# A change to a kernel

A Trainium2 kernel in Tile for eight cores. Each change is traced through the code before it is run; then its result is given, and at the end why.

## The inputs

From the reference program:

~~~python
D_MODEL = 1024
BATCH = 1
SEQ = 1024
DEPTH = 1
CHUNK = 64
D_PLE = 256
N_MIXERS = 4
D_GROUP = D_MODEL // N_MIXERS
D_MIX = N_MIXERS * D_GROUP
HEAD_DIM = 64
N_GROUP_HEADS = D_GROUP // HEAD_DIM
GMLP_BLOCK = 128
DN_CONV = 4
RW_DECAY_LORA = 64
RW_AAA_LORA = 64
RW_GATE_LORA = 128
RW_LNX_EPS = 64e-5
CONF_CONV = 31
D_FF = 256 * round(8 * D_MODEL / (3 * 256))
FFN_CONV = 3
NORM_EPS = 1e-6
LN_EPS = 1e-5
A_COLS = 2 * D_GROUP
B_COLS = 4 * D_GROUP + 2 * N_GROUP_HEADS
C_COLS = 3 * D_GROUP + RW_DECAY_LORA + RW_AAA_LORA + RW_GATE_LORA
D_COLS = 2 * D_GROUP
D_IN = A_COLS + B_COLS + C_COLS + D_COLS
kernel_name = 'hybrid_parallel_group_streaming_encoder'
_first_inputs = setup_float32
_narrow_inputs = setup_float32
~~~

The reference program's inputs, by name, type and shape, before any split over the cores:

~~~text
x: bfloat16 [1, 1024, 1024]
p: bfloat16 [1, 1, 1024, 256]
norm_mix_g: bfloat16 [1, 1024]
w_in: bfloat16 [1, 1024, 3080]
gmlp_v_g: bfloat16 [1, 256]
gmlp_v_b: bfloat16 [1, 256]
gmlp_w_s: bfloat16 [1, 4, 128, 128]
gmlp_b_s: bfloat16 [1, 4, 128]
dn_conv_w: bfloat16 [1, 4, 768]
dn_a_log: bfloat16 [1, 4]
dn_dt_bias: bfloat16 [1, 4]
dn_o_g: bfloat16 [1, 64]
rw_mu: bfloat16 [1, 1024]
rw_w0: bfloat16 [1, 256]
rw_w2: bfloat16 [1, 64, 256]
rw_a0: bfloat16 [1, 256]
rw_a2: bfloat16 [1, 64, 256]
rw_g2: bfloat16 [1, 128, 256]
rw_k_k: bfloat16 [1, 256]
rw_k_a: bfloat16 [1, 256]
rw_r_k: bfloat16 [1, 4, 64]
rw_lnx_g: bfloat16 [1, 256]
rw_lnx_b: bfloat16 [1, 256]
cf_conv_w: bfloat16 [1, 31, 256]
cf_conv_b: bfloat16 [1, 256]
cf_ln_g: bfloat16 [1, 256]
cf_ln_b: bfloat16 [1, 256]
w_out: bfloat16 [1, 1024, 1024]
norm_ffn_g: bfloat16 [1, 1024]
w_ffn_gate: bfloat16 [1, 1024, 2816]
w_ffn_up: bfloat16 [1, 1024, 2816]
ffn_conv_w: bfloat16 [1, 3, 2816]
w_ffn_down: bfloat16 [1, 2816, 1024]
norm_ple_g: bfloat16 [1, 1024]
w_ple_gate: bfloat16 [1, 1024, 1024]
w_ple_proj: bfloat16 [1, 256, 1024]
final_norm_g: bfloat16 [1024]
~~~

## The kernel

This version passes the check below. Parts that the changes do not touch are left out, as marked.

~~~python
from concourse import mybir
import concourse.bass as bass
from concourse.libnrt import PhysicalAddress, get_dma_mask_from_physical, logical_to_physical_core_id
F32 = mybir.dt.float32
BF = mybir.dt.bfloat16
U16 = mybir.dt.uint16
I32 = mybir.dt.int32
ALU = mybir.AluOpType
AF = mybir.ActivationFunctionType
GROUPS = [list(range(8))]
SHARD = ("core_a", "core_b", "hbm")
MUL, ADD, SUB, MAX = ALU.mult, ALU.add, ALU.subtract, ALU.max
def input_shard_spec():
    return {"p": (None, None, SHARD, None)}
def kernel(tc, ins, outs):
    nc = tc.nc
    V, A, G, T, SY = nc.vector, nc.scalar, nc.gpsimd, nc.tensor, nc.sync
    I = {k: v[tuple(slice(None) for _ in v.shape)] for k, v in ins.items()}
    pid = nc.partition_id()
    CA, CB, CC, CD = 0, 512, 1544, 2568
    with tc.sbuf_pool(name="res", bufs=1) as res, tc.psum_pool(name="ps", bufs=8) as psp:
        def sb(name, shape, dt=BF, pool=None, **kw):
            return (pool or res).tile(shape, dt, name=name, tag=kw.pop("tag", name), **kw)
        NB = {"R": 2, "D": 2, "F": 2, "P": 2}
        rot = [0]
        def ps(shape=(128, 512), dt=F32, g=None):
            if g is None:
                g = "RDFPRDFP"[rot[0] % 8]
                rot[0] += 1
            return psp.tile(list(shape), dt, name="ps" + g, tag="ps" + g, bufs=NB[g])
        def mm(out, lhsT, rhs, start=True, stop=True):
            T.matmul(out, lhsT, rhs, start=start, stop=stop)
        def bc(ap, n):
            return ap.unsqueeze(2).broadcast_to([ap.shape[0], ap.shape[1], n])
        def bc1(ap, n):
            return ap.unsqueeze(1).broadcast_to([ap.shape[0], n, ap.shape[1]])
        def tt(eng, out, a, b, op):
            eng.tensor_tensor(out=out, in0=a, in1=b, op=op)
        def ts(out, a, s1, s2, op0, op1=None, eng=None):
            kw = dict(op1=op1) if op1 is not None else {}
            (eng or V).tensor_scalar(out=out, in0=a, scalar1=s1, scalar2=s2, op0=op0, **kw)
        def stt(out, a, s, b, op0, op1):
            V.scalar_tensor_tensor(out=out, in0=a, scalar=s, in1=b, op0=op0, op1=op1)
        def after(ins):
            return tc.issue_after(ins)
        def last():
            return nc.cur_bb.bb.instructions[-1]
        v2 = lambda a: a.rearrange("p (a t) -> p a t", t=128)
        v4 = lambda a: a.rearrange("p (h c) -> p h c", h=4)
        wCA = sb("wCA", [128, 8, 1024], tag="CA")
        wBD = sb("wBD", [128, 8, 2056], tag="BD")
        wup = sb("wup", [128, 8, 2816], tag="U")
        wout = sb("wout", [128, 8, 1024], tag="D")
        def wcol(k, c0, n):
            if c0 < CB:
                return wBD[:, k, 1544 + c0:1544 + c0 + n]
            if c0 < CC:
                return wBD[:, k, c0 - CB:c0 - CB + n]
            if c0 < CD:
                return wCA[:, k, c0 - CC:c0 - CC + n]
            return wBD[:, k, 1032 + c0 - CD:1032 + c0 - CD + n]
# ... lines 62 to 64 left out
        fr = fr_cm.__enter__()
        def fb(name, shape, dt=BF, **kw):
            return sb(name, shape, dt, pool=fr, **kw)
        xh = fb("xh", [32, 1024], tag="c2c")
        r0 = sb("r0", [16, 128])
        r1 = sb("r1", [30, 128])
        r1b = sb("r1b", [22, 128])
        r2 = sb("r2", [128, 128])
        dtb = sb("dtb", [128, 12])
        w2_sb = sb("w2_sb", [64, 256])
        wa2 = sb("wa2", [128, 256])
        wg2 = sb("wg2", [128, 256])
        w0row = sb("w0row", [1, 256])
        cbrow = sb("cbrow", [1, 256])
        gb = sb("gb", [128, 6, 256])
        ogb = sb("ogb", [128, 64])
        wsr = sb("wsr", [128, 4, 128])
        f128 = lambda a: a.rearrange("(r c) -> r c", c=128)
        winv = I["w_in"][0].rearrange("(k p) n -> p k n", p=128)
        def ld_(eng, dst, src):
            eng.dma_start(out=dst, in_=src)
        def wload(c0, c1, w_, d0):
            for kk in (0, 4):
                ld_(SY, w_[:, kk:kk + 4, d0:d0 + c1 - c0], winv[:, kk:kk + 4, c0:c1])
        rows24 = lambda a: a.rearrange("k (r c) -> (k r) c", c=128)
        ident = sb("ident", [128, 128])
        V.memset(ident[:], 1.0)
        G.affine_select(out=ident[:], in_=ident[:], pattern=[[1, 128]], compare_op=ALU.is_equal, fill=0.0,
                        base=0, channel_multiplier=-1)
        ld_(G, r0[0:8, :], f128(I["norm_mix_g"][0]))
# ... lines 95 to 115 left out
        ld_(SY, wg2[:], I["rw_g2"][0])
        ld_(SY, r1b[0:2, :], I["rw_r_k"][0].rearrange("(a b) c -> a (b c)", b=2))
        ld_(SY, r1b[2:6, :], I["gmlp_b_s"][0])
        ld_(SY, r1b[6:14, :], f128(I["norm_ffn_g"][0]))
        ld_(SY, r1b[14:22, :], f128(I["norm_ple_g"][0]))
        ld_(SY, cbrow[:], I["cf_conv_b"])
        wload(CA, CA + 512, wBD, 1544)
        for j, n_ in enumerate(("rw_lnx_g", "rw_lnx_b", "cf_ln_g", "cf_ln_b", "gmlp_v_g", "gmlp_v_b")):
            ld_(SY, gb[:, j, :], I[n_].broadcast_to([128, 256]))
        ld_(SY, ogb[:], I["dn_o_g"].broadcast_to([128, 64]))
        ld_(SY, wsr[:], I["gmlp_w_s"][0].rearrange("h i j -> i h j"))
# ... lines 127 to 133 left out
        def warm(n, w_, m):
            pz = ps(g="F")
            for _ in range(n):
                mm(pz[:, 0:128], w_, m)
        warm(50, ident[:], ident[:])
        V.memset(dtb[:, 0:4], 0.0)
        mhalf = sb("mhalf", [128, 4], F32)
# ... lines 141 to 150 left out
        hsel = sb("hsel", [128, 2])
# ... lines 152 to 154 left out
        identp = sb("identp", [128, 64])
        V.tensor_copy(identp[0:64, :], ident[0:64, 0:64])
        V.tensor_copy(identp[64:128, :], ident[64:128, 64:128])
        def tri(t, op, st, cm, val=1.0, fill=0.0, base=0):
            V.memset(t, val)
            G.affine_select(out=t, in_=t, pattern=[[st, 128]], compare_op=op, fill=fill, base=base, channel_multiplier=cm)
# ... lines 161 to 177 left out
        def rsqrt(dst, src, n, np_=128):
            tt(G, dst, src, mhalf[0:np_, 0:n], ALU.pow)
# ... lines 180 to 182 left out
        def rstd_of(srcs, np_=128, log=True, half=False):
# ... lines 184 to 188 left out
            for n, s in enumerate(srcs):
                j = sb("sqj", [128, 512], BF)
                A.activation(j[0:np_, 0:s.shape[1]], s, AF.Square, scale=(2.0 if half else 1.0) / 32, accum_out=q[:, n:n + 1])
                if n == m - 2:
                    if m == 3:
# ... lines 194 to 196 left out
            if log:
                A.activation(q[:, 4:5], q[:, m - 1:m], AF.Ln, bias=q[:, m - 2:m - 1])
                A.activation(q[:, 3:4], q[:, 4:5], AF.Exp, scale=-0.5)
            else:
                tt(V, q[:, 4:5], q[:, m - 2:m - 1], q[:, m - 1:m], ADD)
                rsqrt(q[:, 3:4], q[:, 4:5], 1, np_)
            return q[:, 3:4]
        cv0 = sb("cv0", [128, 16], F32)
        pt = ps((128, 1024), BF, g="F")
        T.transpose(pt[:, 0:16], r0[:, :], ident[0:16, 0:16])
        V.tensor_copy(cv0[:], pt[:, 0:16])
        omu = sb("omu", [128, 8], F32)
# ... lines 209 to 216 left out
        V.bn_aggr(bah[:, 0:2], bnh[:])
        stt(bah[:, 2:3], bah[:, 0:1], bah[:, 0:1], bah[:, 1:2], MUL, ADD)
        A.activation(bah[:, 2:3], bah[:, 2:3], AF.Ln, bias=eps6[0:32, 0:1])
        A.activation(bah[:, 3:4], bah[:, 2:3], AF.Exp, scale=-0.5)
        rsh = bah[:, 3:4]
        xs = fb("xs", [128, 1024], tag="c2b")
        xsh = fb("xsh", [32, 1024], tag="c2a")
        ts(xs[:, 0:512], x_sb[:, 0:512], rs, None, MUL)
        A.activation(xs[:, 512:1024], x_sb[:, 512:1024], AF.Copy, scale=rs)
        pts = [ps((128, 8, 128), BF, g="RD"[n]) for n in range(2)]
        for k in range(8):
            T.transpose(pts[k // 4][:, k % 4, :], xs[:, k * 128:(k + 1) * 128], ident[:])
        tt(V, hnT[:, 0:4, 32:160], pts[0][:, 0:4, :], bc(cv0[:, 0:4], 128), MUL)
        for k in range(4, 8):
            A.activation(hnT[:, k, 32:160], pts[1][:, k - 4, :], AF.Copy, scale=cv0[:, k:k + 1])
        ts(rsh, rsh, flg[0:32], None, MUL)
        ts(xsh[:], xh[:], rsh, None, MUL)
        pt2 = ps((128, 1024), BF, g="F")
        p2v = pt2[:, 0:256].rearrange("p (k t) -> p k t", t=32)
        for k in range(8):
            T.transpose(p2v[:, k, :], xsh[:, k * 128:(k + 1) * 128], ident[0:32, 0:32])
        tt(V, hnT[:, :, 0:32], p2v, bc(cv0[:, 0:8], 32), MUL)
        hn_done = last()
        def proj(out, c0, t0, t1, n=128):
            for k in range(8):
                mm(out, wcol(k, c0, n), hnT[:, k, t0:t1], k == 0, k == 7)
        def projt(out, c0, n):
            for k in range(8):
                mm(out, hnT[:, k, 32:160], wcol(k, c0, n), k == 0, k == 7)
        pba = ps(g="D")
        projt(pba[:, 0:8], CB + 1024, 8)
        sm = fb("sm", [128, 96], F32)
        s4 = lambda i: sm[:, 4 * i:4 * i + 4]
# ... lines 250 to 253 left out
        tt(V, zb, pba[:, 0:8], dtb[:, 0:8], ADD)
        stt(zn, zb, -1.0, zb, MUL, ALU.min)
        A.activation(ze, zn, AF.Exp)
        A.activation(ea, dtb[:, 8:12], AF.Exp)
        A.activation(ex, ze[:, 4:8], AF.Ln, bias=1.0)
        with tc.issue_after(nc.cur_bb.bb.instructions[-1]):
            A.preload_act_table_set("exp_and_others")
        stt(gg, zb[:, 4:8], 0.0, ex, MAX, ADD)
        stt(gg, gg, -1.0, ea, MUL, MUL)
        stt(be, zb[:, 0:4], 0.0, ze[:, 0:4], ALU.is_ge, MAX)
        ts(tb, ze[:, 0:4], 1.0, None, ADD)
        V.reciprocal(tb, tb)
        tt(V, be, be, tb, MUL)
        cv1 = sb("cv1", [128, 52], F32)
        pt = ps((128, 1024), BF, g="F")
        T.transpose(pt[:, 0:30], r1[:, :], ident[0:30, 0:30])
        V.tensor_copy(cv1[:, 0:30], pt[:, 0:30])
        a0h = sb("a0h", [128, 2], F32)
        ts(a0h[:], cv1[:, 24:26], 0.5, None, MUL)
        kah = sb("kah", [128, 4], F32)
        ts(kah[:, 0:2], cv1[:, 28:30], 0.5, None, MUL)
        ts(kah[:, 2:4], cv1[:, 28:30], -0.5, 1.0, MUL, ADD)
        kks = sb("kks", [128, 2], F32)
        ts(kks[:], cv1[:, 26:28], 1.0 / 256, None, MUL)
        def diag(out, cols):
            n = out.shape[1]
            G.affine_select(out=out, in_=bc(cols, 128), pattern=[[0, n], [1, 128]], compare_op=ALU.is_equal, fill=0.0,
                            base=0, channel_multiplier=-1)
        dgd = fb("dgd", [128, 24, 128])
        diag(dgd[:], cv1[:, 0:24])
        Pm = fb("Pm", [128, 8, 128])
        order = [6, 7, 4, 5, 2, 3, 0, 1]
        def pgroup(g0, g="R"):
            gi = order[g0:g0 + 2]
            pz = ps(g=g)
            pv = pz[:, 0:258].rearrange("p (a t) -> p a t", t=129)
            for j, i in enumerate(gi):
                proj(pv[:, j, :], CC + i * 128, 31, 160)
            def mix(j):
                i = gi[j]
                tm = fb("tm%d" % (i % 2), [128, 128], F32)
                A.activation(tm[:], pv[:, j, 1:129], AF.Identity, scale=omu[:, i:i + 1])
                stt(Pm[:, i, :], pv[:, j, 0:128], cv0[:, 8 + i:9 + i], tm[:], MUL, ADD)
            mix(0)
            if g0 == 0:
                A.activation(txw[:], Pm[0:64, 6, :], AF.Tanh)
                with after(last()):
                    mix(1)
            else:
# ... lines 303 to 308 left out
        thw = fb("thw", [128, 256], F32, tag="t0")
        A.activation(thw[:], pw[:, 0:256], AF.Tanh, scale=0.5)
        ld = fb("ld", [128, 256])
        hE = 0.5 * 0.6065306597126334
# ... lines 313 to 318 left out
        A.activation(Ep[:], pc[:], AF.Exp)
        Em = fb("Em", [128, 2, 128], F32, tag="t1")
        A.activation(Em[:], pc[:, :, 0:128], AF.Exp, scale=-1.0)
        eC = fb("eC", [128, 2, 1], F32)
        A.activation(eC[:], pc[:, :, 128:129], AF.Exp, scale=-1.0)
        pG = ps(g="F")
        gh = fb("gh", [128, 2, 4])
# ... lines 326 to 343 left out
        pa = ps(g="F")
        tha = fb("tha", [128, 2, 128], F32, tag="t2")
        for j in range(2):
            mm(pa[:, j * 128:(j + 1) * 128], wa2[64:128, j * 128:(j + 1) * 128], Pm[64:128, 6, :])
            A.activation(tha[:, j, :], pa[:, j * 128:(j + 1) * 128], AF.Tanh, scale=0.5, bias=a0h[:, j:j + 1])
        kk0 = fb("kk0", [128, 2, 128], F32, tag="t3")
        kp = fb("kp", [128, 2, 128], F32, tag="t4")
# ... lines 351 to 353 left out
        sqk = fb("sqk", [128, 2, 128], tag="h0")
        A.activation(sqk[:], kk0[:], AF.Square)
        pk = ps(g="F")
        for j in range(2):
# ... lines 358 to 362 left out
        AR = fb("AR", [128, 2, 256])
        BK = fb("BK", [128, 2, 256])
        stt(AR[:, :, 0:128], kk0[:], -1.0, Ep[:, :, 128:256], MUL, MUL)
        ts(tha[:], tha[:], 0.5, 0.5, MUL, ADD)
        tt(V, kk0[:], kk0[:], tha[:], MUL)
# ... lines 368 to 373 left out
        pGm = ps((128, 4, 128), g="D")
        with after(pc_done):
            mm(pGm[:], ident[:], bc1(negm[:], 4), True, False)
        for h in range(4):
            for q in range(2):
# ... lines 379 to 386 left out
        def dn(g0, g="D"):
            pz = ps(g=g)
            pv = pz[:, 0:262].rearrange("p (a t) -> p a t", t=131)
            for j in range(2):
                proj(pv[:, j, :], CB + (g0 + j) * 128, 29, 160)
            A.copy(zq[:, g0:g0 + 2, :], pv)
            pcv = ps(g=g)
            for j in range(2):
# ... lines 395 to 397 left out
            ths = fb("ths%d" % (g0 // 2 % 2), [128, 256], F32)
            A.activation(ths[:], pcv[:, 0:256], AF.Tanh, scale=0.5)
            stt(qkv[:, g0:g0 + 2, :], v2(ths[:]), 1.0, v2(pcv[:, 0:256]), ADD, MUL)
        dn(2)
        lvm = sb("lvm", [128, 7, 128])
        with after(hn_done):
            io = sb("io", [128, 2, 128], I32)
            G.iota(io[:, 0, :], pattern=[[1, 128]], base=0, channel_multiplier=0)
# ... lines 406 to 415 left out
        sqq = fb("sqq", [128, 4, 128])
        A.activation(sqq[:, 2:4, :], qkv[:, 2:4, :], AF.Square)
        pq = ps(g="F")
        for j in (2, 3):
# ... lines 420 to 423 left out
        V.reciprocal(ck, sk)
        stt(nck, ck, -1.0, be, MUL, MUL)
        ts(ck, nck, -1.0, None, MUL)
        dn(0)
        scr = sb("scr", [128, 11264], tag="CA")
        def sv(o, n):
            return scr[:, o:o + n]
        cv2 = sb("cv2", [128, 128], F32)
        pt = ps((128, 1024), BF, g="F")
        T.transpose(pt[:, 0:128], r2[:, :], ident[:])
        V.tensor_copy(cv2[:], pt[:, 0:128])
        cvh = fb("cvh", [128, 62], F32)
# ... lines 436 to 444 left out
        def newX(li, gi):
            Xs[gi][li] = fb("X%d_%d" % (gi, li), [128, 4, 128], tag="X%d_%s" % (gi, li % 2 if li else "a"))
            G.tensor_copy(Xs[gi][li][:], bc1(ident[:], 4))
        for li in range(3):
            for gi in range(2):
                newX(li, gi)
        TTs = [v4(sv(gi * 512, 512)) for gi in range(2)]
        lvu = lvm[:].bitcast(U16)
        for gi in range(2):
            G.tensor_copy(TTs[gi], bc1(ident[:], 4))
        def half(ap, li, odd):
            b = 1 << li
            return ap.rearrange("p h (q o c) -> p h q o c", o=2, c=b)[:, :, :, odd, :]
        def full(ap, li):
            return ap.rearrange("p (h q c) -> p h q c", h=4, c=1 << li)
        Ts = [Xs[0][0][:], Xs[1][0][:]]
        def level0(gi, at):
            p1 = ps((128, 512), g="RD"[gi])
            for h in range(4):
                mm(p1[:, h * 64:h * 64 + 64].rearrange("p (q c) -> p q c", c=1), at[:, h, :], half(ident[:].unsqueeze(1), 0, 0)[:, 0])
            V.copy_predicated(half(TTs[gi], 0, 1), half(sup[:].bitcast(U16).unsqueeze(1), 0, 1)
                              .broadcast_to([128, 4, 64, 1]), half(at, 0, 1))
            V.copy_predicated(half(Ts[gi], 0, 0), half(lvu[:, 0, :].unsqueeze(1), 0, 0).broadcast_to([128, 4, 64, 1]),
                              full(p1[:, 0:256], 0))
        pAR = {}
        for h in (2, 3, 0, 1):
            o, j = (h % 2) * 64, h // 2
            pA = pAR[h] = ps(g="PR"[h // 2])
            for q in range(2):
                w_ = pA[:, q * 256:(q + 1) * 256]
                mm(w_[0:64], BK[o:o + 64, j, q * 128:q * 128 + 64], AR[o:o + 64, j, :])
                w3 = w_[64:128].rearrange("p (a t) -> p a t", t=128)
                mm(w3[:, :, 64:128], BK[o:o + 64, j, q * 128 + 64:q * 128 + 128],
                   AR[o:o + 64, j, :].rearrange("p (a t) -> p a t", t=128)[:, :, 64:128])
                mm(w3[:, :, 0:64], BK[o:o + 64, j, q * 128 + 64:q * 128 + 128], zz[o:o + 64, :].rearrange("p (a t) -> p a t", t=64))
            A.activation(Rm[:, h, 0:128], pA[:, 0:128], AF.Copy, scale=rn2[:, h:h + 1])
            if h > 1:
                V.copy_predicated(Rm[:, h, 128:512], mk3u, pA[:, 128:512])
        AT0 = Rm[:, :, 0:128]
        level0(0, AT0)
        Dm = fb("Dm", [128, 4, 256], tag="c2b")
        pAs = [ps((128, 2, 256), g="D") for _ in range(2)]
        for j in range(2):
            for hh in range(2):
                o = hh * 64
                mm(pAs[hh][:, j, 0:128], qkv[o:o + 64, 2 + j, :], qkv[o:o + 64, 2 + j, :])
        for j in range(2):
            for hh in range(2):
                o = hh * 64
                mm(pAs[hh][:, j, 128:256], qkv[o:o + 64, 2 + j, :], qkv[o:o + 64, j, :])
        fill_pe = last()
        for h in range(4):
            stt(Dm[:, h, 0:128], pAs[h % 2][:, h // 2, 0:128], nck[:, h:h + 1], Dx[:, h, :], MUL, MUL)
        AT = [AT0, Dm[:, :, 0:128]]
        level0(1, AT[1])
        for hh in range(2):
            dsl = Dx[:].rearrange("p (j b) t -> p j b t", b=2)[:, :, hh, :]
            tt(V, Dm[:].rearrange("p (j b) a -> p j b a", b=2)[:, :, hh, 128:256], pAs[hh][:, :, 128:256], dsl, MUL)
        for h in range(2):
            V.copy_predicated(Rm[:, h, 128:512], mk3u, pAR[h][:, 128:512])
        A.activation(sqq[:, 0:2, :], qkv[:, 0:2, :], AF.Square)
        fill_act = last()
        with after(fill_pe):
            dn(4, "F")
        pq2 = ps(g="F")
        for j in range(2):
            mm(pq2[:, 2 * j:2 * j + 2], sqq[:, j, :], hsel[:])
        ts(epq, pq2[:, 0:4], 4e-6, 64e-6, ADD, MUL)
        rsqrt(rnk, sk, 4)
        stt(nrmk, sk, 0.5, rnk, MUL, MUL)
        rhsR = fb("rhsR", [128, 4, 128])
        tmR = fb("tmR", [128, 3, 256])
        rhsD = fb("rhsD", [128, 4, 128])
        kdD = fb("kdD", [128, 4, 64])
        qd = fb("qd", [128, 2, 128], F32)
        def side():
            pt = ps((128, 8, 128), BF, g="F")
            for j in range(2):
                T.transpose(pt[:, j, :], AR[:, j, 0:128], ident[:])
                T.transpose(pt[:, 2 + j, :], BK[:, j, 0:128], ident[:])
                T.transpose(pt[:, 4 + j, :], BK[:, j, 128:256], ident[:])
                T.transpose(pt[:, 6 + j, :], Pm[:, 4 + j, :], ident[:])
            A.copy(rhsR[:, :, 64:128], pt[:, 0:2, :].rearrange("p a (b c) -> p (a b) c", c=64))
            A.copy(tmR[:], pt[:, 2:8, :].rearrange("p (a b) c -> p a (b c)", a=3))
            pX = ps(g="F")
            for h in range(4):
                mm(pX[:, h * 64:(h + 1) * 64], Rm[:, h, 256:384], tmR[:, 2, h * 64:(h + 1) * 64])
            A.copy(rhsR[:, :, 0:64], v4(pX[:, 0:256]))
            pt = ps((128, 8, 128), BF, g="F")
            for j in range(2):
                T.transpose(pt[:, j, :], qkv[:, 4 + j, :], ident[:])
                T.transpose(pt[:, 2 + j, :], qkv[:, 2 + j, :], ident[:])
            vT = pt[:, 0:2, :].rearrange("p a (b c) -> p (a b) c", c=64)
            kT = pt[:, 2:4, :].rearrange("p a (b c) -> p (a b) c", c=64)
            tt(V, rhsD[:, :, 0:64], vT, bc(nrmk, 64), MUL)
            tt(V, rhsD[:, :, 64:128], kT, bc(eG, 64), MUL)
            tt(V, kdD[:], kT, bc(ekd, 64), MUL)
            tt(V, qd[:], qkv[:, 0:2, :], eGb[:], MUL)
        side()
        pt = ps((128, 1024), BF, g="F")
        T.transpose(pt[:, 0:22], r1b[:, :], ident[0:22, 0:22])
        V.tensor_copy(cv1[:, 30:52], pt[:, 0:22])
        late = fb("late", [128, 3072], tag="dgd")
        o_t = late[:, 0:1024]
        oT = late[:, 1024:2048].rearrange("p (k t) -> p k t", t=128)
        hcf = fb("hcf", [128, 2, 158])
        for j in range(2):
            pz = ps(g="F")
            with after(fill_pe):
                proj(pz[:, 0:158], CD + j * 128, 2, 160)
                proj(pz[:, 256:414], CD + 256 + j * 128, 2, 160)
            thc = fb("thc", [128, 158], F32)
            A.activation(thc[:], pz[:, 256:414], AF.Tanh, scale=0.5)
            stt(hcf[:, j, :], thc[:], 1.0, pz[:, 0:158], ADD, MUL)
        pcf = ps(g="P")
        for j in range(2):
            dst = pcf[:, j * 128:(j + 1) * 128]
            mm(dst, ones_r[:], cbrow[:, j * 128:(j + 1) * 128], True, False)
            for q0, q1, d in taps[j]:
                for q in range(q0, q1):
                    mm(dst, hcf[:, j, q:q + 128], d[:, q - q0, :], False, q == 30)
        def lnorm(out, src, eps, g, b, nm, eng):
            st = fb("st" + nm, [128, 6], F32)
            ag = fb("ag" + nm, [128, 4], F32)
            V.bn_stats(st[:], src)
            V.bn_aggr(ag[:, 0:2], st[:])
            ts(ag[:, 2:3], ag[:, 1:2], eps, None, ADD)
            rsqrt(ag[:, 3:4], ag[:, 2:3], 1)
            ts(out, src, ag[:, 0:1], ag[:, 3:4], SUB, MUL)
            tt(eng, out, out, g, MUL)
            tt(eng, out, out, b, ADD)
        gh2 = late[:, 2048:2560].rearrange("p (a c) -> p a c", a=2)
        with after(fill_act):
            A.activation(gh2, gb[:, 2:4, :], AF.Copy, scale=0.5)
        hc = fb("hc", [128, 256], F32, tag="ths0")
        thh = fb("thh", [128, 256], F32, tag="ths1")
        lnorm(hc[:], pcf[:, 0:256], 1e-5, gh2[:, 0, :], gh2[:, 1, :], "c", V)
        A.activation(thh[:], hc[:], AF.Tanh)
        stt(o_t[:, 768:1024], thh[:], 1.0, hc[:], ADD, MUL)
        pt = ps((128, 8, 128), BF, g="F")
        for h in range(4):
            T.transpose(pt[:, h, :], wsr[:, h, :], ident[:])
        wsT = fb("wsT", [128, 4, 128])
        V.tensor_copy(wsT[:], pt[:, 0:4, :])
        V.memset(wsT[64:128, :, 0:64], 0.0)
        ogh = fb("ogh", [128, 64])
        ts(ogh[:], ogb[:], 0.5, None, MUL)
        sxg = fb("sxg", [128, 128])
        with after(fill_act):
            A.activation(sxg[:], Pm[:, 7, :], AF.Tanh, scale=0.5)
        ts(sxg[:], sxg[:], 0.5, 0.5, MUL, ADD)
        pg = ps(g="F")
        gC = fb("gC", [128, 256], F32)
        mm(pg[:, 0:256], sxg[:], wg2[:])
        A.copy(gC[:], pg[:, 0:256])
        bon = fb("bon", [128, 2, 128], tag="h1")
        for j in range(2):
            stt(bon[:, j, :], Pm[:, j, :], cv1[:, 30 + j:31 + j], kp[:, j, :], MUL, MUL)
        pb = ps(g="F")
        for j in range(2):
            mm(pb[:, 2 * j:2 * j + 2], bon[:, j, :], hsel[:])
        bns = s4(18)
        V.tensor_copy(bns, pb[:, 0:4])
        bv = fb("bv", [128, 256], F32)
        tt(G, v4(bv[:]), v4(tmR[:, 2, :]), bc(bns, 64), MUL)
        tt(G, bv[:], bv[:], gb[:, 1, :], ADD)
        tt(G, bv[:], bv[:], gC[:], MUL)
        tt(G, gC[:], gC[:], gb[:, 0, :], MUL)
        pz = ps(g="F")
        projt(pz[:, 0:256], CB + 768, 256)
        sg = fb("sg", [128, 256], F32)
        A.activation(sg[:], pz[:, 0:256], AF.Tanh, scale=0.5)
        stt(sg[:], sg[:], 1.0, pz[:, 0:256], ADD, MUL)
        tt(G, v4(sg[:]), v4(sg[:]), bc1(ogh[:], 4), MUL)
        pu_ = ps(g="P")
        with after(fill_pe):
            projt(pu_[:], CA, 512)
        zg = fb("zg", [128, 512], F32)
        t1 = fb("t1_", [128, 512], F32, tag="c2c")
        A.activation(t1[:], pu_[:], AF.Square)
        ts(t1[:], t1[:], 0.044715, 1.0, MUL, ADD)
        tt(V, t1[:], t1[:], pu_[:], MUL)
        A.activation(t1[:], t1[:], AF.Tanh, scale=0.7978845608028654)
        stt(zg[:], t1[:], 1.0, pu_[:], ADD, MUL)
        vn = fb("vn", [128, 256], F32)
        lnorm(vn[:], zg[:, 256:512], 4e-5, gb[:, 4, :], gb[:, 5, :], "g", V)
        vb = fb("vb", [128, 256])
        A.copy(vb[:], vn[:])
        psv = ps(g="F")
        for h in range(4):
            mm(psv[:, h * 64:(h + 1) * 64], wsT[:, h, :], vb[:, h * 64:(h + 1) * 64])
        sva = fb("sva", [128, 256], F32, tag="vn")
        tt(V, v4(sva[:]), v4(psv[:, 0:256]), bc(cv1[:, 32:36], 64), ADD)
        stt(o_t[:, 0:256], zg[:, 0:256], 0.5, sva[:], MUL, MUL)
        def otr(i0):
            pt = ps((128, 8, 128), BF, g="F")
            for j in range(2):
                T.transpose(pt[:, j, :], o_t[:, (i0 + j) * 128:(i0 + j + 1) * 128], ident[:])
            A.copy(oT[:, i0:i0 + 2, :], pt[:, 0:2, :])
            return nc.cur_bb.bb.instructions[-1]
        otr(6)
        fin_otr = otr(0)
        with after(fin_otr):
            A.preload_act_table_set("natural_log_exp_and_others")
        with tc.high_priority(offset=1200):
            for li in range(1, 7):
                for gi in range(2):
                    g = "RD"[gi]
                    if li >= 3:
                        newX(li, gi)
                    X = Xs[gi][li][:]
                    p1 = ps((128, 512), g=g)
                    for h in range(4):
                        mm(p1[:, h * 64:h * 64 + 64].rearrange("p (q c) -> p q c", c=1 << li), AT[gi][:, h, :],
                           half(Ts[gi], li, 0)[:, h])
                    mk = half(lvu[:, li, :].unsqueeze(1), li, 0)
                    V.copy_predicated(half(X, li, 0), mk.broadcast_to([128, 4, 64 >> li, 1 << li]), full(p1[:, 0:256], li))
                for gi in range(2):
                    g = "RD"[gi]
                    X = Xs[gi][li][:]
                    p2 = ps((128, 512), g=g)
                    if 0 < li < 6:
                        for h in range(4):
                            mm(p2[:, h * 64:h * 64 + 64].rearrange("p (q c) -> p q c", c=1 << li), TTs[gi][:, h, :],
                               half(X, li, 0)[:, h])
                    for h in range(4):
                        mm(p2[:, 256 + h * 64:320 + h * 64].rearrange("p (q c) -> p q c", c=1 << li), X[:, h, :],
                           half(TTs[gi], li, 1)[:, h])
                    if 0 < li < 6:
                        (V.tensor_copy if gi == 0 else A.copy)(half(Ts[gi], li, 0), full(p2[:, 0:256], li))
                    A.copy(half(TTs[gi], li, 1), full(p2[:, 256:512], li))
            uw = []
            for gi in range(2):
                pu = ps((128, 4, 128), g="RD"[gi])
                rh = rhsR if gi == 0 else rhsD
                for h in range(4):
                    mm(pu[:, h, :], TTs[gi][:, h, :], rh[:, h, :])
                u = v4(sv(2048 + gi * 512, 512))
                tt(V, u, pu[:], bc(rn2[:] if gi == 0 else ck, 128), MUL)
                uw.append(u)
            pMs = [ps((128, 2, 128), g="RD"[gi]) for gi in range(2)]
            for h in range(4):
                o, j = (h % 2) * 64, h // 2
                B_h, K_h, V_h = (tmR[:, q, h * 64:(h + 1) * 64] for q in range(3))
                mm(pMs[0][o:o + 64, j, 0:64], uw[0][:, h, 64:128], B_h)
                mm(pMs[0][o:o + 64, j, 64:128], B_h, uw[0][:, h, 0:64], True, False)
                mm(pMs[0][o:o + 64, j, 64:128], K_h, V_h, False, True)
            for h in range(4):
                o, j = (h % 2) * 64, h // 2
                mm(pMs[1][o:o + 64, j, 0:64], uw[1][:, h, 64:128], kdD[:, h, :])
                mm(pMs[1][o:o + 64, j, 64:128], kdD[:, h, :], uw[1][:, h, 0:64])
            dI = fb("dI", [128, 4, 64], F32)
            eGp = fb("eGp", [128, 2], F32)
            for o in (0, 64):
                G.tensor_copy(eGp[o:o + 64, :], eGC.rearrange("p (a b) -> p a b", b=2)[o:o + 64, :, o // 64])
            for j in range(2):
                ts(dI[:, j, :], identp[:], eC[:, j, :], None, MUL, eng=G)
                ts(dI[:, 2 + j, :], identp[:], eGp[:, j:j + 1], None, MUL, eng=G)
            MN = v4(sv(3072, 512))
            for j in range(2):
                stt(MN[:, j, 0:64], pMs[0][:, j, 0:64], eC[:, j, :], dI[:, j, :], MUL, ADD)
            A.copy(MN[:, 0:2, 64:128], pMs[0][:, :, 64:128])
            tt(V, MN[:, 2:4, 0:64], dI[:, 2:4, :], pMs[1][:, :, 0:64], SUB)
            A.copy(MN[:, 2:4, 64:128], pMs[1][:, :, 64:128])
            ev = sv(6144, 4096).rearrange("p (r f) -> p r f", r=8)
            with tc.collective(replica_groups=GROUPS, shared_outs=[ev], sems=1) as cc:
                (rsem,) = cc.sems
                cc.remote_dma_broadcast_einops(ev, MN.rearrange("p a b -> p (a b)"), remote_sem=rsem,
                                               repeat="R p f -> S p R f")
                cc.wait_inc(rsem, 16, acquire=[ev])
            Qp = v4(sv(3584, 512))
            pQ = ps((128, 4, 128), g="R")
            for gi in range(2):
# ... lines 718 to 721 left out
            tt(V, qd[:], qd[:], pQ[:, 2:4, :], SUB)
            A.copy(Qp[:, 2:4, :], qd[:])
            qr = fb("qr", [128, 2, 128], F32, tag="t3")
            tt(V, qr[:], pQ[:, 0:2, :], AR[:, :, 128:256], ADD)
# ... lines 726 to 728 left out
            G.memset(Ssel[:], 0.0)
        with tc.high_priority(offset=1200):
            Sall = sv(4096, 2048).rearrange("p (r a b) -> p r a b", a=4, b=64)
            V.memset(Sall[:, 0], 0.0)
# ... lines 733 to 742 left out
            V.tensor_copy(Ssel[0:64, :, 0:64].unsqueeze(1), Sall[0:64, bass.ds(pid, 1)])
            A.copy(Ssel[64:128, :, 64:128].unsqueeze(1), Sall[64:128, bass.ds(pid, 1)])
        pYs = []
        for gi in range(2):
# ... lines 747 to 757 left out
        pos = [ps(g="P") for n in range(2)]
        with after(last()):
            for i, k in enumerate((6, 7, 0, 1)):
                for n in range(2):
                    mm(pos[n][:], oT[:, k, :], wout[:, k, n * 512:(n + 1) * 512], i == 0, False)
        yR = fb("yR", [128, 256], F32, tag="t1")
        st4 = fb("st4", [128, 4, 6], F32)
        ag4 = fb("ag4", [128, 4, 2], F32)
# ... lines 766 to 770 left out
        A.activation(vre, ag4[:, :, 1], AF.Ln, bias=eps6[:, 1:2])
        A.activation(rsr, vre, AF.Exp, scale=-0.5)
        yD = fb("yD", [128, 256], F32, tag="t0")
        sqD = fb("sqD", [128, 256], F32, tag="e2")
        ssd, rsd = s4(19), s4(20)
        for h in range(4):
            A.activation(sqD[:, h * 64:(h + 1) * 64], pYs[1][:, h * 64:(h + 1) * 64], AF.Square, scale=0.125,
                         accum_out=ssd[:, h:h + 1])
        tt(V, ssd, ssd, epq, ADD)
        A.activation(ssd, ssd, AF.Ln)
        A.activation(rsd, ssd, AF.Exp, scale=-0.5)
        tt(V, v4(yR[:]), v4(pYs[0][:, 0:256]), bc(ag4[:, :, 0], 64), SUB)
        for h in range(4):
            A.activation(yD[:, h * 64:(h + 1) * 64], pYs[1][:, h * 64:(h + 1) * 64], AF.Copy, scale=rsd[:, h:h + 1])
        tt(V, yR[:], yR[:], gC[:], MUL)
        tt(V, v4(yR[:]), v4(yR[:]), bc(rsr, 64), MUL)
        tt(V, o_t[:, 512:768], yR[:], bv[:], ADD)
        otr(4)
        tt(V, o_t[:, 256:512], yD[:], sg[:], MUL)
        otr(2)
        PCS = [slice(0, 512), slice(512, 768), slice(768, 1024)]
# ... lines 792 to 797 left out
        ld_(SY, trig[:, 0:8], ev[0:1, 7, 0:8])
        with after(last()):
            for f0 in range(12, 22, 2):
                sl = slice(f0 * 128, (f0 + 2) * 128)
                ld_(SY, wup[:, :, sl], wuv[:, :, sl])
            wgA = sb("wgA", [128, 8, 2048], tag="BD")
            for f0 in range(0, 16, 2):
                sl = slice(f0 * 128, (f0 + 2) * 128)
                ld_(SY, wgA[:, :, sl], wgv[:, :, sl])
            wgBt = sb("wgB", [128, 11264], tag="CA")
            wgB = wgBt[:, 0:6144].rearrange("p (k n) -> p k n", k=8)
            wpj = wgBt[:, 6144:8192].rearrange("p (k n) -> p k n", k=2)
# ... lines 810 to 815 left out
        fr_cm.__exit__(None, None, None)
        with tc.sbuf_pool(name="back", bufs=1, reuse_waits="tile") as bk:
            def kb(name, shape, dt=BF, **kw):
                return sb(name, shape, dt, pool=bk, **kw)
            hs = kb("hs", [128, 1024])
# ... lines 821 to 824 left out
            def add_T(dst, gcol, base, inc, pcs, fill, **kw):
                pts = [ps((128, 8, 128), BF, g="RDF"[n]) for n in range(3)]
                for n, c in enumerate(pcs):
                    tt(V, hs[:, c], psl(inc, c), base[:, c], ADD)
                    k0, k1 = c.start // 128, c.stop // 128
                    for k in range(k0, k1):
                        T.transpose(pts[n][:, k - k0, :], hs[:, k * 128:(k + 1) * 128], ident[:])
                    tr = last()
                    if n == 0:
                        for k in range(k1):
                            A.activation(dst[:, k, :], pts[0][:, k, :], AF.Copy, scale=cv1[:, gcol + k:gcol + k + 1])
                    else:
                        tt(V, dst[:, k0:k1, :], pts[n][:, 0:k1 - k0, :], bc(cv1[:, gcol + k0:gcol + k1], 128), MUL)
                    if n == 1:
                        fill()
                ev_ = last()
                with after(ev_):
                    rs = rstd_of([hs[:, c] for c in pcs], **kw)
                    vl = [i_ for i_ in nc.cur_bb.bb.instructions if i_.engine == mybir.EngineType.DVE][-1]
                with after(vl):
                    for c in pcs:
                        tt(V, h_sb[:, c], psl(inc, c), base[:, c], ADD)
# ... lines 847 to 851 left out
            pr = ps(g="F")
            for q in range(2):
                mm(pr[:, 0:128], rhl[:, q:q + 1].broadcast_to([128, 128]), ident[:], q == 0, q == 1)
            rsb = kb("rsb", [128, 128], F32)
            A.copy(rsb[:], pr[:, 0:128])
            with after(last()):
                A.preload_act_table_set("silu_and_others")
            hst = kb("hst", [128, 8, 2])
# ... lines 860 to 863 left out
            V.memset(hev[:, 0, :], 0.0)
            with tc.collective(replica_groups=GROUPS, shared_outs=[hev[:, 1:9, :]], sems=1) as cc:
                (rsem,) = cc.sems
                cc.remote_dma_broadcast_einops(hev[:, 1:9, :], hst[:].rearrange("p a b -> p (a b)"), remote_sem=rsem,
# ... lines 868 to 870 left out
            ld_(SY, trig[:, 8:16], hev[0:1, 8, 0:8])
            with after(last()):
                for f0 in range(0, 22, 2):
                    w_ = wd[f0 // 2]
# ... lines 875 to 881 left out
            for f0 in range(0, 22, 4):
                nf = min(4, 22 - f0)
                pu = ps((128, 4, 128))
                for j, k in [(j, k) for j in range(nf) for k in range(8)]:
                    with after(tr):
                        mm(pu[:, j, :], wup[:, k, (f0 + j) * 128:(f0 + j + 1) * 128], hTu[:, k, :], k == 0, k == 7)
                tt(V, upT[:, f0:f0 + nf, :], pu[:, 0:nf, :], bc1(rsb[:], nf), MUL)
            for f0 in range(0, 22, 3):
# ... lines 890 to 901 left out
                for j in range(nf):
                    A.activation(c01[:, 0, j, :], pv[:, j, 0:128], AF.Copy, scale=w3(0, j))
                    if j < 2:
                        A.activation(c01[:, 1, j, :], pv[:, j, 1:129], AF.Copy, scale=w3(1, j))
                tt(V, c2[:, 0:nf, :], pv[:, 0:nf, 2:130], bc(cv2[:, 106 + f0:106 + f0 + nf], 128), MUL)
                n2 = min(nf, 2)
                tt(V, c01[:, 0, 0:n2, :], c01[:, 0, 0:n2, :], c01[:, 1, 0:n2, :], ADD)
                if nf == 3:
                    stt(c01[:, 0, 2, :], pv[:, 2, 1:129], w3(1, 2), c01[:, 0, 2, :], MUL, ADD)
                tt(V, c2[:, 0:nf, :], c2[:, 0:nf, :], c01[:, 0, 0:nf, :], ADD)
                A.activation(c2[:, 0:nf, :], c2[:, 0:nf, :], AF.Silu)
# ... lines 913 to 922 left out
            hsl = [slice(n * 512, (n + 1) * 512) for n in range(2)]
            pt = ps((128, 1024), BF, g="F")
            for j in range(2):
                T.transpose(pt[:, j * 128:(j + 1) * 128], p_sb[:, j * 128:(j + 1) * 128], ident[:])
            V.tensor_copy(pT, v2(pt[:, 0:256]))
            pjs = [None, None]
            def pproj():
                for n in range(2):
                    pjs[n] = ps(g="P")
                    for k in range(2):
                        mm(pjs[n][:], pT[:, k, :], wpj[:, k, hsl[n]], k == 0, k == 1)
# ... lines 934 to 939 left out
            for n in range(2):
                A.activation(pp[:, hsl[n]], pjs[n][:], AF.Copy, scale=0.5)
            for n in range(2):
                tt((V, G)[n], h_sb[:, hsl[n]], h_sb[:, hsl[n]], pp[:, hsl[n]], ADD)
            tp = tv(8192, 2048).bitcast(F32)
            for c, g in zip(PC2, "RDF"):
                pz = ps(g=g)[:, 0:c.stop - c.start]
                for k in range(8):
                    with after(tr):
                        mm(pz, hT3[:, k, :], wpg[:, k, c], k == 0, k == 7)
                A.activation(tp[:, c], pz, AF.Tanh, scale=rs)
            prev = None
            for c in PC2:
                for f in (lambda: tt(V, tp[:, c], tp[:, c], pp[:, c], MUL), lambda: tt(V, h_sb[:, c], h_sb[:, c], tp[:, c], ADD)):
                    if prev is None:
                        f()
                    else:
                        with after(prev):
                            f()
                    prev = last()
            with after(prev):
                rs = rstd_of([h_sb[:, c] for c in PC2], log=False)
                for c in PC2:
                    tt(V, hg[:, c], h_sb[:, c], fgb[:, c], MUL)
            qsl = [slice(q * 256, (q + 1) * 256) for q in range(4)]
            for q, c in enumerate(qsl):
                if q % 2:
                    A.activation(y[:, c], hg[:, c], AF.Copy, scale=rs)
                else:
                    ts(y[:, c], hg[:, c], rs, None, MUL)
            ld_(SY, outs[0][0, 0:128, :], y)
            with tc.collective(replica_groups=GROUPS, shared_outs=[fin], sems=4) as cc:
                for arm in tc.SwitchCoreId([mybir.EngineType.Pool]):
                    rank = arm.logical % 8
# ... lines 974 to 978 left out
                    for n in range(4):
# ... lines 980 to 982 left out
                        else:
                            cc.wait_inc(cc.sems[n], sum(bin(m_).count("1") for m_ in masks[1:]), acquire=[fin[:, n]])
            with tc.If(nc.sync.partition_id() == 0):
                for n in range(4):
                    SY.dma_start(out=outs[0][0, 128:1024, qsl[n]].rearrange("(q p) c -> p q c", p=128),
                                 in_=fin[:, n, 1:8, :])
~~~

## The check

Each version is built for the chip and then run in the instruction-level simulator with its race detector on. The run must end, and the outputs must be finite and agree with the reference within bounds. A version can fail by a data race, a semaphore race, a deadlock, NaN or inf, wrong values, a read of memory that it has not written, or a refusal by the build. The simulator fills memory that was never written with NaN and refuses most reads of bytes that still belong to an earlier tile. Tile gives a tile its slot at its first write; tiles of one tag take their slots in the order in which the code first writes them, while other ready work may be reordered; a deadlock over slots is found when the kernel is built.

## Change 1, to the kernel above

~~~diff
--- before.py
+++ after.py
@@ -541,15 +541,12 @@
             tt(V, kdD[:], kT, bc(ekd, 64), MUL)
             tt(V, qd[:], qkv[:, 0:2, :], eGb[:], MUL)
         side()
-        pt = ps((128, 1024), BF, g="F")
-        T.transpose(pt[:, 0:22], r1b[:, :], ident[0:22, 0:22])
-        V.tensor_copy(cv1[:, 30:52], pt[:, 0:22])
         late = fb("late", [128, 3072], tag="dgd")
         o_t = late[:, 0:1024]
         oT = late[:, 1024:2048].rearrange("p (k t) -> p k t", t=128)
         hcf = fb("hcf", [128, 2, 158])
         for j in range(2):
-            pz = ps(g="F")
+            pz = ps(g="P")
             with after(fill_pe):
                 proj(pz[:, 0:158], CD + j * 128, 2, 160)
                 proj(pz[:, 256:414], CD + 256 + j * 128, 2, 160)
@@ -576,47 +573,16 @@
         gh2 = late[:, 2048:2560].rearrange("p (a c) -> p a c", a=2)
         with after(fill_act):
             A.activation(gh2, gb[:, 2:4, :], AF.Copy, scale=0.5)
-        hc = fb("hc", [128, 256], F32, tag="ths0")
-        thh = fb("thh", [128, 256], F32, tag="ths1")
-        lnorm(hc[:], pcf[:, 0:256], 1e-5, gh2[:, 0, :], gh2[:, 1, :], "c", V)
-        A.activation(thh[:], hc[:], AF.Tanh)
-        stt(o_t[:, 768:1024], thh[:], 1.0, hc[:], ADD, MUL)
+        pt = ps((128, 1024), BF, g="F")
+        T.transpose(pt[:, 0:22], r1b[:, :], ident[0:22, 0:22])
+        V.tensor_copy(cv1[:, 30:52], pt[:, 0:22])
         pt = ps((128, 8, 128), BF, g="F")
         for h in range(4):
             T.transpose(pt[:, h, :], wsr[:, h, :], ident[:])
         wsT = fb("wsT", [128, 4, 128])
         V.tensor_copy(wsT[:], pt[:, 0:4, :])
         V.memset(wsT[64:128, :, 0:64], 0.0)
-        ogh = fb("ogh", [128, 64])
-        ts(ogh[:], ogb[:], 0.5, None, MUL)
-        sxg = fb("sxg", [128, 128])
-        with after(fill_act):
-            A.activation(sxg[:], Pm[:, 7, :], AF.Tanh, scale=0.5)
-        ts(sxg[:], sxg[:], 0.5, 0.5, MUL, ADD)
-        pg = ps(g="F")
-        gC = fb("gC", [128, 256], F32)
-        mm(pg[:, 0:256], sxg[:], wg2[:])
-        A.copy(gC[:], pg[:, 0:256])
-        bon = fb("bon", [128, 2, 128], tag="h1")
-        for j in range(2):
-            stt(bon[:, j, :], Pm[:, j, :], cv1[:, 30 + j:31 + j], kp[:, j, :], MUL, MUL)
-        pb = ps(g="F")
-        for j in range(2):
-            mm(pb[:, 2 * j:2 * j + 2], bon[:, j, :], hsel[:])
-        bns = s4(18)
-        V.tensor_copy(bns, pb[:, 0:4])
-        bv = fb("bv", [128, 256], F32)
-        tt(G, v4(bv[:]), v4(tmR[:, 2, :]), bc(bns, 64), MUL)
-        tt(G, bv[:], bv[:], gb[:, 1, :], ADD)
-        tt(G, bv[:], bv[:], gC[:], MUL)
-        tt(G, gC[:], gC[:], gb[:, 0, :], MUL)
-        pz = ps(g="F")
-        projt(pz[:, 0:256], CB + 768, 256)
-        sg = fb("sg", [128, 256], F32)
-        A.activation(sg[:], pz[:, 0:256], AF.Tanh, scale=0.5)
-        stt(sg[:], sg[:], 1.0, pz[:, 0:256], ADD, MUL)
-        tt(G, v4(sg[:]), v4(sg[:]), bc1(ogh[:], 4), MUL)
-        pu_ = ps(g="P")
+        pu_ = ps(g="F")
         with after(fill_pe):
             projt(pu_[:], CA, 512)
         zg = fb("zg", [128, 512], F32)
@@ -636,6 +602,40 @@
         sva = fb("sva", [128, 256], F32, tag="vn")
         tt(V, v4(sva[:]), v4(psv[:, 0:256]), bc(cv1[:, 32:36], 64), ADD)
         stt(o_t[:, 0:256], zg[:, 0:256], 0.5, sva[:], MUL, MUL)
+        ogh = fb("ogh", [128, 64])
+        ts(ogh[:], ogb[:], 0.5, None, MUL)
+        sxg = fb("sxg", [128, 128])
+        with after(fill_act):
+            A.activation(sxg[:], Pm[:, 7, :], AF.Tanh, scale=0.5)
+        ts(sxg[:], sxg[:], 0.5, 0.5, MUL, ADD)
+        pg = ps(g="F")
+        gC = fb("gC", [128, 256], F32)
+        mm(pg[:, 0:256], sxg[:], wg2[:])
+        A.copy(gC[:], pg[:, 0:256])
+        bon = fb("bon", [128, 2, 128], tag="h1")
+        for j in range(2):
+            stt(bon[:, j, :], Pm[:, j, :], cv1[:, 30 + j:31 + j], kp[:, j, :], MUL, MUL)
+        pb = ps(g="F")
+        for j in range(2):
+            mm(pb[:, 2 * j:2 * j + 2], bon[:, j, :], hsel[:])
+        bns = s4(18)
+        V.tensor_copy(bns, pb[:, 0:4])
+        bv = fb("bv", [128, 256], F32)
+        tt(G, v4(bv[:]), v4(tmR[:, 2, :]), bc(bns, 64), MUL)
+        tt(G, bv[:], bv[:], gb[:, 1, :], ADD)
+        tt(G, bv[:], bv[:], gC[:], MUL)
+        tt(G, gC[:], gC[:], gb[:, 0, :], MUL)
+        pz = ps(g="F")
+        projt(pz[:, 0:256], CB + 768, 256)
+        sg = fb("sg", [128, 256], F32)
+        A.activation(sg[:], pz[:, 0:256], AF.Tanh, scale=0.5)
+        stt(sg[:], sg[:], 1.0, pz[:, 0:256], ADD, MUL)
+        tt(G, v4(sg[:]), v4(sg[:]), bc1(ogh[:], 4), MUL)
+        hc = fb("hc", [128, 256], F32, tag="ths0")
+        thh = fb("thh", [128, 256], F32, tag="ths1")
+        lnorm(hc[:], pcf[:, 0:256], 1e-5, gh2[:, 0, :], gh2[:, 1, :], "c", V)
+        A.activation(thh[:], hc[:], AF.Tanh)
+        stt(o_t[:, 768:1024], thh[:], 1.0, hc[:], ADD, MUL)
         def otr(i0):
             pt = ps((128, 8, 128), BF, g="F")
             for j in range(2):
~~~

### Trace

1. The diff, hunk by hunk.
 - Hunk 1: the r1b transpose (tag psF) and its copy into `cv1[:, 30:52]` leave the place after `side()`. The two conformer `pz` tiles go from psF to psP.
 - Hunk 2: the r1b block reappears after `gh2`. The `hc`/`thh` block, `ogh`, `sxg`, `pg`, `gC`, `bon`, `pb`, `bv`, the second `pz` and `sg` leave. `pu_` goes from psP to psF.
 - Hunk 3: the removed blocks return unchanged after `stt(o_t[:, 0:256], ...)`, first `ogh` to `sg`, then `hc`/`thh`.

2. Moved write of `cv1[:, 30:52]`. Could a reader now come before it? Printed readers are `cv1[:, 30 + j:31 + j]` in `bon`, `cv1[:, 32:36]` in `sva` and `gcol` in `add_T`. Between old and new place stand `late`, `hcf`, `proj`, `pcf` and `gh2`, and none names `cv1`. `sva` and `bon` both follow the new `V.tensor_copy(cv1[:, 30:52], pt[:, 0:22])`. The rebinding of `pt` is harmless because the copy precedes the wsr `pt`.

3. psP has `NB["P"]` = 2 slots. First-write order: `pAR[0]` and `pAR[1]` (`"PR"[h // 2]` gives P for h = 0, 1), then `pz` j=0, `pz` j=1, `pcf`, and later `pos[0]`, `pos[1]`.
 - `pz` j=0 needs one pAR slot. Last readers are `V.copy_predicated(Rm[:, h, 128:512], mk3u, pAR[h][:, 128:512])` for h = 0, 1. They stand before `dn(4, "F")` and need `pAR` and `mk3u`, not `pz`.
 - `pz` j=1 takes the other pAR slot.
 - `pcf` takes a slot after `stt(hcf[:, j, :], thc[:], 1.0, pz[:, 0:158], ADD, MUL)`, the last reader of a `pz`. Its matmuls need both `hcf` halves anyway.
 - `pcf` now lives until `lnorm(hc[:], pcf[:, 0:256], ...)`. Does a P tile in between need two slots? `pu_` left the tag, so the next printed ones are the `pos` pair, after that lnorm. No cycle shows.

4. psF also has 2 slots. After `side()` the order is r1b `pt`, wsr `pt`, `pu_`, `psv`, `pg`, `pb`, `pz`, `otr(6)`, `otr(0)`.
 - First trips: `pt` is freed by the cv1 copy, the second by `V.tensor_copy(wsT[:], pt[:, 0:4, :])`.
 - Middle: `pu_` is read until `stt(zg[:], t1[:], 1.0, pu_[:], ADD, MUL)`. `psv` depends on zg, and only one other slot is wanted meanwhile. `psv` ends at `sva`.
 - Last: `pg` ends at `A.copy(gC...)`, `pb` at the `bns` copy, `pz` at the `sg` stt. `otr(6)` needs `o_t[:, 768:1024]`, whose chain reads `pcf`, in P. Every release stands earlier in the code than the write that needs it, so no wait runs backwards.

5. PSUM shapes. `pu_` is 512 fp32 = 2 KiB, one bank; the bf16 (128, 1024) F tiles are 2 KiB too. In `pz`, columns 0:158 finish before 256:414 start. The Trainium skill's PSUM page says a starting matmul clears the bank's bits, not data, so the finished group stands.

6. SBUF tags of moved tiles. `hc` and `thh` use ths0/ths1, last read in `dn(4)` and `dn(2)`; no tile of the crossed code has those tags. `t1` has tag c2c, `sva` has tag vn; neither is crossed by another user. `bon` keeps h1. `kp` (t4), `Pm` and `tmR` are not overwritten by the crossed printed code. `zg` is a separate tile. No size changes.

7. `late` takes dgd's slot at its first write, still `A.activation(gh2, ...)`, after dgd's last reads by `dn(4)`. `gh2` occupies 2048:2560, `oT` 1024:2048, `o_t` 0:1024. Can the later lnorm read a clobbered gh2? `otr` writes only oT, so gh2 stays intact.

8. Edges and engines. `after(fill_pe)` and `after(fill_act)` point at earlier instructions. GpSimd operands `bns`, `tmR`, `gC`, `sg`, `ogh` are SBUF; `bns` is still copied out of PSUM first. In `lnorm`, `rsqrt` takes `ag` columns from SBUF.

9. Table preload after `fin_otr`. Could a Tanh slip behind it? `otr(0)` is first written after `otr(6)`, which needs thh. `sg` lacks such a chain on every schedule, but the back end puts a load before activations that need one, by the Trainium skill's ScalarE page, so values stand.

10. Left-out lines (718 to 757) may hold further P or F tiles; they follow all the code touched. The riskiest access is `pcf`, held across the GMLP block in P; moving `pu_` to F closes it. The forecast is a pass.

Verdict before the run: it passes the check (chance of passing: 90 in 100).

### Result

The version passed the check.

## Why change 1 passed

A near version read memory that it had not written, or went out of bounds:

~~~text
concourse.bass_interp.WorkerFailure: Worker process crashed during simulation: 3 (exit code 1)
Worker 3 raised RuntimeError: Attempt to read data for sbuf tensor cv1_357 (id: 53) accessed memory that's uninitialized
~~~

From that version to this one:

~~~diff
--- before.py
+++ after.py
@@ -574,4 +574,7 @@
         with after(fill_act):
             A.activation(gh2, gb[:, 2:4, :], AF.Copy, scale=0.5)
+        pt = ps((128, 1024), BF, g="F")
+        T.transpose(pt[:, 0:22], r1b[:, :], ident[0:22, 0:22])
+        V.tensor_copy(cv1[:, 30:52], pt[:, 0:22])
         pt = ps((128, 8, 128), BF, g="F")
         for h in range(4):
@@ -600,7 +603,4 @@
         tt(V, v4(sva[:]), v4(psv[:, 0:256]), bc(cv1[:, 32:36], 64), ADD)
         stt(o_t[:, 0:256], zg[:, 0:256], 0.5, sva[:], MUL, MUL)
-        pt = ps((128, 1024), BF, g="F")
-        T.transpose(pt[:, 0:22], r1b[:, :], ident[0:22, 0:22])
-        V.tensor_copy(cv1[:, 30:52], pt[:, 0:22])
         ogh = fb("ogh", [128, 64])
         ts(ogh[:], ogb[:], 0.5, None, MUL)
~~~

The place where the reorder could most easily have broken is the first reader of the late bias columns. Change 1 pulls the GMLP block ahead of `bon`, so the first printed reader of `cv1[:, 30:52]` becomes `tt(V, v4(sva[:]), v4(psv[:, 0:256]), bc(cv1[:, 32:36], 64), ADD)`. Those columns are written only by `V.tensor_copy(cv1[:, 30:52], pt[:, 0:22])`; the earlier copy fills just `cv1[:, 0:30]`. In this version the late copy stands after `gh2` and before the wsr transposes, so it precedes both `sva` and `bon`.

The rule comes from the code and the message: dependencies follow the order in which the code writes accesses, so a read written before the only write of its bytes has no writer to wait for.

The near version differs only in that the three lines stand after `stt(o_t[:, 0:256], zg[:, 0:256], 0.5, sva[:], MUL, MUL)`. There `sva` reads columns 32 to 35 unwritten. The message names `cv1_357` as uninitialized; it does not name the reading instruction, but `sva` is the only reader of `cv1` between the two places of the copy, and `bon` still follows the copy there.

The tag moves hold too: two psP slots serve `pz`, `pz`, `pcf`, and `pu_` in psF leaves `pcf` alone in its tag until its lnorm.

On a chip. No chip run of this version is shown, and a pass in the simulator leaves that open.

The trace in hindsight. Step 2 decided it: it lists the readers of `cv1[:, 30:52]` and finds that `sva` and `bon` "both follow the new" copy. The near version's failure is what that check excludes.

Step 10 says that the left-out lines "718 to 757" "follow all the code touched", which is true of the printed order. Step 9 argues from the Trainium skill that a load is placed before each activation that needs one; that rests on the skill's page.

Steps 3 and 4 recount correctly: two slots each, releases before the writes that need them. The pass settles the slot doubt, as a deadlock would have been found at the build.

To carry over. When a block that reads part of a constant tile is moved up, find the copy that fills exactly those columns and check that it is still written before the first reader, since an earlier copy may fill only other columns of the same tile.
